# A change to a kernel

A Trainium2 kernel in Tile. Each change is traced through the code before it is run; then its result is given, and at the end why.

## The inputs

From the reference program:

~~~python
D_MODEL = 2048
BATCH = 1
SEQ = 256
DEPTH = 1
D_FF = 5632
EPS = 1e-6
SSM_WIDTH = 1024
SSM_GROUP = 16
SSM_GROUPS = SSM_WIDTH // SSM_GROUP
SSM_STATE = 64
DT_MIN = 1e-3
DT_MAX = 1e-1
N_HEADS = 16
N_KV = 4
HEADS_PER_KV = N_HEADS // N_KV
HEAD_DIM = 64
CMP_LEN = 32
CMP_STRIDE = 16
CMP_HID = 256
SEL_BLOCK = 64
N_SEL = 16
WINDOW = 512
Q_BLOCK = 128
SEL_FORCE = 1e4
NEG_INF = -1e30
N_BUCKETS = 32
MAX_DIST = 1024
Q_COLS = N_HEADS * HEAD_DIM
KV_COLS = N_KV * HEAD_DIM
NSA_GATE_COLS = 3 * N_HEADS
IN_COLS = SSM_WIDTH + Q_COLS + 6 * KV_COLS + NSA_GATE_COLS + 2 * D_MODEL
kernel_name = "hybrid_s5_nsa_macaron_block"
~~~

The reference program's inputs, by name, type and shape:

~~~text
x: float32 [1, 256, 2048]
ffn1_pre_g: float32 [1, 2048]
ffn1_w_gate: float32 [1, 2048, 5632]
ffn1_w_up: float32 [1, 2048, 5632]
ffn1_w_down: float32 [1, 5632, 2048]
ffn1_post_g: float32 [1, 2048]
mix_pre_g: float32 [1, 2048]
w_in: float32 [1, 2048, 7728]
ssm_a_re: float32 [1, 64, 64]
ssm_a_im: float32 [1, 64, 64]
ssm_log_dt: float32 [1, 64]
ssm_b_re: float32 [1, 64, 64, 16]
ssm_b_im: float32 [1, 64, 64, 16]
ssm_c_re: float32 [1, 64, 16, 64]
ssm_c_im: float32 [1, 64, 16, 64]
ssm_d: float32 [1, 1024]
ssm_glu_w1: float32 [1, 1024, 2048]
ssm_glu_w2: float32 [1, 1024, 2048]
cmp_pos: float32 [1, 32, 64]
cmp_k_w1: float32 [1, 2048, 256]
cmp_k_w2: float32 [1, 256, 64]
cmp_v_w1: float32 [1, 2048, 256]
cmp_v_w2: float32 [1, 256, 64]
nsa_w_o: float32 [1, 1024, 2048]
w_out: float32 [1, 2048, 2048]
mix_post_g: float32 [1, 2048]
ffn2_pre_g: float32 [1, 2048]
ffn2_w_gate: float32 [1, 2048, 5632]
ffn2_w_up: float32 [1, 2048, 5632]
ffn2_w_down: float32 [1, 5632, 2048]
ffn2_post_g: float32 [1, 2048]
rel_bias: float32 [32, 16]
~~~

## The kernel

This version passes the check below. Parts that the changes do not touch are left out, as marked.

~~~python
import math
import numpy as np
import concourse.bass as bass
import concourse.tile as tile
from concourse import bacc, mybir
from concourse.bass_utils import run_bass_kernel_spmd
F32 = mybir.dt.float32
F32R = mybir.dt.float32r
I32 = mybir.dt.int32
AF = mybir.ActivationFunctionType
ALU = mybir.AluOpType
AX = mybir.AxisListType
PSUM = bass.MemoryType.PSUM
DRAM = bass.MemoryType.DRAM
D = 2048
DFF = 5632
NT = 2
KD = D // 128
NBD = D // 512
KF = DFF // 128
NBF = DFF // 512
NQ = 8
EPS = 1e-6
NEG = -1e30
# ... lines 25 to 30 stand in the diff
LN2_LO = -2.12194440e-4
PI2_A = 6.28125
PI2_B = 0.0019350051879882812
PI2_C = 2 * math.pi - PI2_A - PI2_B
GELU_C = math.sqrt(2.0 / math.pi)
BUCKET_STARTS = list(range(16)) + [16, 21, 27, 35, 46, 59, 77, 99, 128, 166, 216, 256]
# ... lines 37 to 81 stand in the diff
    es = ExitStack()
    cp = es.enter_context(tc.tile_pool(name="const", bufs=1))
    st = es.enter_context(tc.tile_pool(name="stage", bufs=4))
    ap_ = es.enter_context(tc.tile_pool(name="act", bufs=1))
    wk = es.enter_context(tc.tile_pool(name="work", bufs=WORK_BUFS))
    dp = es.enter_context(tc.tile_pool(name="scratch", bufs=1, space=DRAM))
    ps = es.enter_context(tc.tile_pool(name="acc", bufs=4, space=PSUM))
    tp = es.enter_context(tc.tile_pool(name="tp", bufs=2, space=PSUM))
    xp = es.enter_context(tc.tile_pool(name="xp", bufs=2, space=PSUM))
    def work(dt=F32):
        return wk.tile([128, 512], dt, name="wk", tag="wk")
    ident = cp.tile([128, 128], F32, name="ident")
    G.memset(ident, 1.0)
    G.affine_select(out=ident, in_=ident, compare_op=ALU.is_equal, fill=0.0, base=0,
# ... lines 96 to 150 stand in the diff
        p = transpose4(nat)
        if gain is None:
            s = slice(4 * c, 4 * c + 4)
            S.activation(act_h[t][:, s, :], p, AF.Copy, scale=0.25)
            V.scalar_tensor_tensor(act_l[t][:, s, :], p, 0.25, act_h[t][:, s, :].bitcast(F32),
                                   op0=ALU.mult, op1=ALU.subtract)
            return
        for k in range(4):
            kk = 4 * c + k
            g = gains[:, gain, kk:kk + 1]
            S.activation(act_h[t][:, kk, :], p[:, k, :], AF.Copy, scale=g)
            V.scalar_tensor_tensor(act_l[t][:, kk, :], p[:, k, :], g, act_h[t][:, kk, :].bitcast(F32),
                                   op0=ALU.mult, op1=ALU.subtract)
    def square_sum(src, dst):
        j = work()
        S.activation(j, src, AF.Square, accum_out=dst)
    def rms_factor(sums, half, nm):
        f = 4.0 if half else 1.0
        s1 = cp.tile([128, 1], F32, name=nm + "s", tag=nm + "s")
        r = cp.tile([128, 1], F32, name=nm, tag=nm)
        V.tensor_reduce(s1, sums, axis=AX.X, op=ALU.add)
        V.tensor_scalar(s1, s1, f / D, f * EPS, op0=ALU.mult, op1=ALU.add)
        G.tensor_tensor(r, s1, mhalf, op=ALU.pow)
        return r
    def stats(nm):
        return [cp.tile([128, 4], F32, name=f"{nm}{t}", tag=f"{nm}{t}") for t in range(NT)]
    class Post:
        def __init__(self, gain_ap, half, resid, dst, nxt, nm):
# ... lines 179 to 245 stand in the diff
    coi2 = cp.tile([128, 2, 32], F32, name="coi2")
    a4r2 = cp.tile([128, 2, 32], F32, name="a4r2")
    a4i2 = cp.tile([128, 2, 32], F32, name="a4i2")
    def s5_params():
        w = work().rearrange("p (a b) -> p a b", b=32)
        w2 = work().rearrange("p (a b) -> p a b", b=32)
# ... lines 252 to 255 left out
        lr, li, ld = w[:, 0, :], w[:, 1, :], w[:, 2, :]
        dt, e1, mag = w[:, 3, :], w[:, 4, :], w[:, 5, :]
        t0, t1, t2, t3 = (w[:, 6 + i, :] for i in range(4))
# ... lines 259 to 288 left out
        S.activation(t2, t3, AF.Sin, scale=0.5)
        tt(t2, t2, t2, op=ALU.mult)
        ts(t2, t2, -2.0, None, op0=ALU.mult)
        tt(nre, mag, t2, op=ALU.mult)
        tt(nre, nre, e1, op=ALU.add)
        tt(nim, mag, t1, op=ALU.mult)
        ts(ar, nre, 1.0, None, op0=ALU.add)
# ... lines 296 to 298 left out
        tt(t1, li, li, op=ALU.mult)
        tt(t0, t0, t1, op=ALU.add)
        V.reciprocal(t0, t0)
        tt(t1, nre, lr, op=ALU.mult)
        tt(t2, nim, li, op=ALU.mult)
        tt(t1, t1, t2, op=ALU.add)
        tt(cor, t1, t0, op=ALU.mult)
        tt(t1, nim, lr, op=ALU.mult)
        tt(t2, nre, li, op=ALU.mult)
        tt(t1, t1, t2, op=ALU.subtract)
# ... lines 309 to 312 left out
        for step in range(2):
            orr = yr if step == 0 else a4r2[:, 0, :]
            oi = yi if step == 0 else a4i2[:, 1, :]
            tt(t0, xr, xr, op=ALU.mult)
            tt(t1, xi, xi, op=ALU.mult)
            tt(t2, xr, xi, op=ALU.mult)
            tt(orr, t0, t1, op=ALU.subtract)
            ts(oi, t2, 2.0, None, op0=ALU.mult)
# ... lines 321 to 326 stand in the diff
        w = work()
        w2 = work()
        nc.scalar.dma_start(w[:16, :32], a["rel_bias"])
        r = w2[:16, :384]
        G.memset(r[:, 256:384], -NEG)
        G.tensor_scalar(r[:, 240:256], w[:16, 16:32], -1.0, None, op0=ALU.mult)
        for b in range(16, 27):
            lo, hi = BUCKET_STARTS[b], BUCKET_STARTS[b + 1]
            G.tensor_scalar(r[:, 256 - hi:256 - lo], w[:16, 31 - b:32 - b].to_broadcast([16, hi - lo]),
                            -1.0, None, op0=ALU.mult)
        nc.scalar.dma_start(rb_one, r)
        nc.scalar.dma_start(rb_dram, rb_one.rearrange("(o h) m -> o (h m)", o=1).to_broadcast([128, 16 * 384]))
# ... lines 339 to 345 stand in the diff
        qT = mp.tile([128, NQ, 256], F32, name="qT")
        kT = mp.tile([128, 2, 2, 256], F32, name="kT")
        vN = mp.tile([128, NT, 512], F32, name="vN")
        kvc = mp.tile([128, 2, 4, 128], F32, name="kvc")
        gates = [mp.tile([128, 48], F32, name=f"gates{t}") for t in range(NT)]
        def tick(kk):
# ... lines 352 to 457 stand in the diff
            for i in range(4):
                for q in range(4):
                    S.activation(ys[32 * q:32 * q + 32, i, :], yp[32 * i:32 * i + 32, 0, 64 * q:64 * q + 64], AF.Copy)
            V.tensor_tensor(yf, yf, yp[:, 1, :], op=ALU.add)
            gelu2(yf, y2)
            oh = yth[:, ct].rearrange("p (n i) -> p i n", i=4)
            ol = ytl[:, ct].rearrange("p (n i) -> p i n", i=4)
            S.activation(oh, ys, AF.Copy, scale=0.5)
            V.scalar_tensor_tensor(ol, ys, 0.5, oh.bitcast(F32), op0=ALU.mult, op1=ALU.subtract)
        def gelu2(y, t):
            S.activation(t, y, AF.Square)
            V.tensor_scalar(t, t, GELU_C * 0.044715, GELU_C, op0=ALU.mult, op1=ALU.add)
            V.tensor_tensor(t, t, y, op=ALU.mult)
            S.activation(t, t, AF.Tanh)
# ... lines 472 to 479 stand in the diff
        for t in range(NT):
            p = transpose4(natural(acc, t))
# ... lines 482 to 488 stand in the diff
            for hf in range(2):
                for par in range(2):
                    for w in range(2):
                        S.activation(kvc[64 * par:64 * par + 64, w, hf::2, 64 * t:64 * t + 64],
                                     p[64 * hf:64 * hf + 64, w, :, :, par], AF.Copy)
        for b in range(2):
            acc = block(act, KD, tick=tick)
            for t in range(NT):
# ... lines 497 to 511 stand in the diff
        otl = npl.tile([128, NQ, 256], F32R, name="otl")
        tb = npl.tile([128, 16, 256], F32, name="tb")
        nc.scalar.dma_start(tb, bass.AP(tensor=rb_dram.tensor, offset=rb_dram.offset + 127,
                                        ap=[[16 * 384 - 1, 128], [384, 16], [1, 256]]))
        t31 = npl.tile([128, 1], F32, name="t31")
        G.memset(t31, 1.0)
        G.affine_select(out=t31, in_=t31, compare_op=ALU.is_ge, fill=0.0, base=-31,
                        pattern=[[0, 1]], channel_multiplier=1)
        pos = npl.tile([128, 16], F32, name="pos")
        nc.scalar.dma_start(pos, a["cmp_pos"])
        w2c = npl.tile([128, 2, 2, 64], F32, name="w2c")
        nc.scalar.dma_start(w2c, a["cmp_w2"])
        hid = npl.tile([128, 2, 2, 4, 32], F32, name="hid")
        G.memset(hid, 0.0)
# ... lines 526 to 547 stand in the diff
            for m in range(2):
                V.tensor_scalar(hid[:, w, m, :, 0:15], y[:, m], 0.5, None, op0=ALU.mult)
            if w == 0:
                kp = xp.tile([128, 2, 16], F32, name="xp", tag="xp")
                for hf in range(2):
# ... lines 553 to 556 left out
            else:
                vp = xp.tile([128, 64], F32, name="xp", tag="xp")
                for m in range(2):
                    T.matmul(vp, hid[:, 1, m].rearrange("p g i -> p (g i)"), w2c[:, 1, m, :],
                             start=m == 0, stop=m == 1)
                V.tensor_copy(vcN, vp)
# ... lines 563 to 569 stand in the diff
            for hf in range(2):
                hs = slice(64 * hf, 64 * hf + 64)
                sp = xp.tile([128, 8, 16], F32, name="xp", tag="xp")
                for j in range(4):
                    for aa in range(2):
                        T.matmul(sp[:, 2 * j + aa, :], qT[hs, 4 * aa + j, t * 128:(t + 1) * 128],
                                 kcT[hs, aa, :], start=True, stop=True)
# ... lines 577 to 583 stand in the diff
            V.tensor_reduce(sm_, pc, axis=AX.X, op=ALU.add)
            V.reciprocal(sm_, sm_)
            V.tensor_tensor(sm_, sm_, gates[t][:, 0:16], op=ALU.mult)
            if t == 0:
                V.tensor_scalar(sm_, sm_, t31, None, op0=ALU.mult)
            V.tensor_tensor(pc, pc, sm_.unsqueeze(2).to_broadcast([128, 16, ni]), op=ALU.mult)
            p = transpose4(pw)
            S.activation(pcT[t], p, AF.Copy)
        pieces = {}
        def probs(pr, t, hf):
            aa, j = pr // 4, pr % 4
            hd = 4 * j + 2 * aa + hf
            nk = 128 * (t + 1)
# ... lines 597 to 603 stand in the diff
            for b in range(2):
                V.tensor_tensor_reduce(out=P[:, b, :nk], in0=sp[:, b, :nk], in1=tb[:, hd, off:off + nk],
                                       op0=ALU.add, op1=ALU.min, scale=1.0, scalar=3e38,
                                       accum_out=sx[:, b:b + 1])
                S.activation(P[:, b, :nk], P[:, b, :nk], AF.Exp, scale=-1.0, bias=sx[:, b:b + 1],
                             accum_out=sx[:, 2 + b:3 + b])
            V.reciprocal(sx[:, 2:4], sx[:, 2:4])
# ... lines 611 to 630 stand in the diff
                        T.matmul(op[hs], vN[:, kb, 256 * b + 64 * g:256 * b + 64 * g + 64], pt[:, b, kb, :],
                                 start=b == 0 and kb == 0, stop=False, tile_position=(0, 64 * hf))
                T.matmul(op[hs], vcN[32 * g:32 * g + 32, :], pcT[t][32 * g:32 * g + 32, j, :],
                         start=False, stop=True, tile_position=(32 * g, 64 * hf))
            cs = slice(t * 128, (t + 1) * 128)
            S.activation(oth[:, pr, cs], op, AF.Copy)
# ... lines 637 to 641 left out
        for pr in range(NQ):
# ... lines 643 to 646 left out
        for nb in range(NBD):
            for ab in range(2):
                acc = block(act, KD, tick=tick)
                for t in range(NT):
                    w = work()
                    S.activation(w, acc[t], AF.Tanh, scale=rh[t])
# ... lines 653 to 659 stand in the diff
            return oth[:, kk, t * 128:(t + 1) * 128], otl[:, kk, t * 128:(t + 1) * 128]
        pend = []
        def tick2(kk):
            if kk == 4 and pend:
                pend.pop()()
        for nb in range(NBD):
            sg = {}
# ... lines 667 to 681 left out
            zo = block(olhs, 8)
            for t in range(NT):
                V.scalar_tensor_tensor(sg[1, t], sg[1, t], 1.0, zo[t], op0=ALU.add, op1=ALU.mult)
                V.scalar_tensor_tensor(w2[t], sg[1, t], 2.0, w2[t], op0=ALU.mult, op1=ALU.add)
            def fin(nb=nb, w2=w2):
                for t in range(NT):
# ... lines 688 to 721 stand in the diff
    w = w.reshape(k // (128 * group), group, 128, n // 512, 512)
    return np.ascontiguousarray(w.transpose(3, 0, 2, 1, 4)).reshape(-1, 128, group * 512)
def _merge(parts, nb):
    parts = [p.reshape(nb, -1, 128, 1024) for p in parts]
    return np.ascontiguousarray(np.concatenate(parts, axis=1)).reshape(-1, 128, 1024)
# ... lines 727 to 732 left out
def layout(i):
# ... lines 734 to 745 left out
    ssm, q, kc, vc, ks, vs, kw, vw, gn, ga, gb = (w[:, cut[j]:cut[j + 1]] for j in range(11))
# ... lines 747 to 751 left out
    d["w_in"] = _tiles(np.concatenate([ssm, ks, kw, vs, vw, kc, vc, q] + gg, axis=1))
# ... lines 753 to 756 left out
    d["w_mix"] = _merge([_tiles(f["ssm_glu_w2"]), _tiles(f["ssm_glu_w1"]), _tiles(wo)], NBD)
    d["w_out"] = _tiles(f["w_out"])
    st = lambda v: v.reshape(32, 2, 64).transpose(1, 2, 0).reshape(128, 32)
# ... lines 760 to 784 left out
~~~

## The check

Each version is built for the chip and then run in the instruction-level simulator with its race detector on. The run must end, and the outputs must be finite and agree with the reference within bounds. A version can fail by a data race, a semaphore race, a deadlock, NaN or inf, wrong values, a read of memory that it has not written, or a refusal by the build. The simulator fills memory that was never written with NaN and refuses most reads of bytes that still belong to an earlier tile. Tile gives a tile its slot at its first write; tiles of one tag take their slots in the order in which the code first writes them, while other ready work may be reordered; a deadlock over slots is found when the kernel is built.

## Change 1, to the kernel above

~~~diff
--- before.py
+++ after.py
@@ -25,6 +25,7 @@
 RAW_BUFS = 4
 SPLIT_BUFS = 4
 AHEAD = 2
+SCAN_ENGINE = lambda nc: nc.gpsimd
 WORK_BUFS = 12
 MAGIC = 12582912.0
 LN2_HI = 0.693359375
@@ -37,45 +38,49 @@
 class Stream:
     def __init__(self, tc, pool, items):
         self.nc = tc.nc
-        self.tc = tc
         self.pool = pool
         self.items = items
         self.raw = {}
         self.parts = {}
+        self.alloc = {}
         self.pos = 0
-        for i in range(min(RAW_BUFS, len(items))):
-            self._load(i)
-    def _load(self, i):
-        if i >= len(self.items) or i in self.raw:
-            return
-        ap, k, c = self.items[i]
-        t = self.pool.tile([128, 1024], F32, name="raw", tag="raw", bufs=RAW_BUFS)
-        self.nc.sync.dma_start(t[:, : k * c], ap)
-        self.raw[i] = t[:, : k * c].rearrange("p (k c) -> p k c", k=k)
-    def _split(self, i):
-        if i >= len(self.items) or i in self.parts:
-            return
+        self.loaded = 0
+        self.split = 0
+    def load(self, n):
+        while self.loaded < min(self.split + RAW_BUFS, n, len(self.items)):
+            ap, k, c, _ = self.items[self.loaded]
+            t = self.pool.tile([128, 1024], F32, name="raw", tag="raw", bufs=RAW_BUFS)
+            self.nc.sync.dma_start(t[:, : k * c], ap)
+            self.raw[self.loaded] = t[:, : k * c].rearrange("p (k c) -> p k c", k=k)
+            self.loaded += 1
+    def _split(self):
         nc = self.nc
-        ap, k, c = self.items[i]
-        r = self.raw[i]
-        h = self.pool.tile([128, 1024], F32R, name="hi", tag="hi", bufs=SPLIT_BUFS)
-        l = self.pool.tile([128, 1024], F32R, name="lo", tag="lo", bufs=SPLIT_BUFS)
-        h = h[:, : k * c].rearrange("p (k c) -> p k c", k=k)
-        l = l[:, : k * c].rearrange("p (k c) -> p k c", k=k)
+        i = self.split
+        ap, k, c, group = self.items[i]
+        if group is None:
+            hl = [self.pool.tile([128, 1024], F32R, name=n, tag=n, bufs=SPLIT_BUFS) for n in ("hi", "lo")]
+        elif group in self.alloc:
+            t = self.alloc[group]()
+            hl = [t[:, :1024], t[:, 1024:]]
+        else:
+            return False
+        r = self.raw.pop(i)
+        h, l = (x[:, : k * c].rearrange("p (k c) -> p k c", k=k) for x in hl)
         nc.scalar.activation(h, r, AF.Copy)
         nc.vector.tensor_tensor(l, r, h.bitcast(F32), op=ALU.subtract)
         self.parts[i] = (h, l)
-        self.raw[i] = None
+        self.split += 1
+        return True
     def next(self):
         i = self.pos
         self.pos += 1
-        for j in range(i, i + AHEAD + 1):
-            self._load(j)
-            self._split(j)
-        for j in range(i, i + AHEAD + RAW_BUFS + 1):
-            self._load(j)
+        while self.split < min(i + AHEAD + 1, len(self.items)):
+            self.load(i + RAW_BUFS + AHEAD + 1)
+            if not self._split():
+                break
+        self.load(i + RAW_BUFS + AHEAD + 1)
         return self.parts.pop(i)
-def body(tc, a, tap=None):
+def body(tc, a):
     from contextlib import ExitStack
     nc = tc.nc
     V, S, G, T = nc.vector, nc.scalar, nc.gpsimd, nc.tensor
@@ -96,55 +101,82 @@
                     pattern=[[-1, 128]], channel_multiplier=1)
     mhalf = cp.tile([128, 1], F32, name="mhalf")
     V.memset(mhalf, -0.5)
+    items = []
+    def queue(ap, first=None, last=None, n=None, k=2, c=512):
+        n = ap.shape[0] if n is None else n
+        for i in range(n):
+            group = first if i < 8 else last if i >= n - 8 else None
+            items.append((ap[i], k, c, group))
+    queue(a["ffn1_gu"], first="f1")
+    queue(a["ffn1_d"], last="l1")
+    queue(a["w_in"][0:56], first="f2")
+    items.append((a["w_gate"], KD, 48, None))
+    queue(a["w_in"][56:])
+    queue(a["w_mix"])
+    queue(a["w_out"], last="l2")
+    queue(a["ffn2_gu"], first="f3")
+    queue(a["ffn2_d"], last="l3")
+    stream = Stream(tc, st, items)
     xs = [[None] * 4 for _ in range(NT)]
-    for c in range(4):
-        for t in range(NT):
+    def load_x(t):
+        for c in range(4):
             xs[t][c] = work()
             nc.sync.dma_start(xs[t][c], a["x"][t * 128:(t + 1) * 128, c * 512:(c + 1) * 512])
+    load_x(0)
     gains = cp.tile([128, 3, KD], F32, name="gains")
     nc.scalar.dma_start(gains, a["gains"])
-    items = []
-    for nm in ("ffn1_gu", "ffn1_d"):
-        items += [(a[nm][i], 2, 512) for i in range(a[nm].shape[0])]
-    n_in = a["w_in"].shape[0]
-    items += [(a["w_in"][i], 2, 512) for i in range(56)]
-    items.append((a["w_gate"], KD, 48))
-    items += [(a["w_in"][i], 2, 512) for i in range(56, n_in)]
-    for nm in ("w_mix", "w_out", "ffn2_gu", "ffn2_d"):
-        items += [(a[nm][i], 2, 512) for i in range(a[nm].shape[0])]
-    stream = Stream(tc, st, items)
+    stream.load(2)
+    load_x(1)
+    stream.load(RAW_BUFS)
     background = []
     def pump(n=1):
         for _ in range(n):
             if background:
                 background.pop(0)()
-    def block(lhs, nk, width=512, tick=None):
+    def block(lhs, nk, width=512, tick=None, held=0, between=None):
         acc = [ps.tile([128, 512], F32, name="acc", tag="acc") for _ in range(NT)]
+        def products(parts, kk, t):
+            wh, wl = parts
+            for k in range(wh.shape[1]):
+                lh, ll = lhs(t, kk + k)
+                o = acc[t][:, :width]
+                T.matmul(o, lh, wh[:, k, :], start=kk + k == 0, stop=False)
+                T.matmul(o, lh, wl[:, k, :], start=False, stop=False)
+                T.matmul(o, ll, wh[:, k, :], start=False, stop=kk + k == nk - 1)
         kk = 0
+        kept = []
         while kk < nk:
-            wh, wl = stream.next()
-            n = wh.shape[1]
-            for k in range(n):
+            parts = stream.next()
+            if kk < nk - held:
                 for t in range(NT):
-                    lh, ll = lhs(t, kk)
-                    o = acc[t][:, :width]
-                    T.matmul(o, lh, wh[:, k, :], start=kk == 0, stop=False)
-                    T.matmul(o, lh, wl[:, k, :], start=False, stop=False)
-                    T.matmul(o, ll, wh[:, k, :], start=False, stop=kk == nk - 1)
-                kk += 1
+                    products(parts, kk, t)
+            else:
+                products(parts, kk, 0)
+                kept.append((parts, kk))
+            kk += parts[0].shape[1]
             if tick is not None:
                 tick(kk)
+        if held:
+            if between is not None:
+                between(acc)
+            for parts, k0 in kept:
+                products(parts, k0, 1)
         return acc
+    def keep(name):
+        pool = tc.tile_pool(name=name, bufs=1, reuse_waits="tile")
+        pl = pool.__enter__()
+        stream.alloc[name] = lambda: pl.tile([128, 2048], F32R, name="kept", tag="kept", bufs=8)
+        return pool
     def transpose4(src, cols=128, n=4):
         p = tp.tile([128, n, 128], F32, name="tp", tag="tp")
         for k in range(n):
             T.transpose(p[:, k, :], src[:, k * cols:(k + 1) * cols], ident)
         return p
-    act_h = act_l = None
-    def new_act():
-        nonlocal act_h, act_l
-        act_h = [ap_.tile([128, KD, 128], F32R, name=f"ah{t}", tag=f"ah{t}") for t in range(NT)]
-        act_l = [ap_.tile([128, KD, 128], F32R, name=f"al{t}", tag=f"al{t}") for t in range(NT)]
+    act_h = [None] * NT
+    act_l = [None] * NT
+    def new_act(t):
+        act_h[t] = ap_.tile([128, KD, 128], F32R, name=f"ah{t}", tag=f"ah{t}")
+        act_l[t] = ap_.tile([128, KD, 128], F32R, name=f"al{t}", tag=f"al{t}")
     def act(t, kk):
         return act_h[t][:, kk, :], act_l[t][:, kk, :]
     def to_act(nat, t, c, gain):
@@ -179,67 +211,110 @@
             self.g, self.half, self.resid, self.dst, self.nxt, self.nm = gain_ap, half, resid, dst, nxt, nm
             self.ss = stats("po" + nm)
             self.tmp = [[None] * 4 for _ in range(NT)]
-            self.r = None
-        def take(self, acc, nb):
-            gb = work()
-            nc.sync.dma_start(gb, self.g[0:1, nb * 512:(nb + 1) * 512].partition_broadcast(128))
+            self.r = [None] * NT
+            self.rn = [None] * NT
+            self.ssn = stats("pr" + nm)
+        def gain(self, nb):
+            self.gb = work()
+            nc.sync.dma_start(self.gb, self.g[0:1, nb * 512:(nb + 1) * 512].partition_broadcast(128))
+        def take(self, acc, nb, t):
+            square_sum(acc[t], self.ss[t][:, nb:nb + 1])
+            self.tmp[t][nb] = work()
+            V.tensor_tensor(self.tmp[t][nb], acc[t], self.gb, op=ALU.mult)
+        def steps(self, t):
+            if self.nxt is not None:
+                new_act(t)
+            self.r[t] = rms_factor(self.ss[t], self.half, f"rp{self.nm}{t}")
+            for c in range(4):
+                res = work()
+                rs = slice(t * 128, (t + 1) * 128)
+                cs = slice(c * 512, (c + 1) * 512)
+                nc.sync.dma_start(res, self.resid[rs, cs])
+                h = self.tmp[t][c]
+                V.scalar_tensor_tensor(h, h, self.r[t], res, op0=ALU.mult, op1=ALU.add)
+                nc.sync.dma_start(self.dst[rs, cs], h)
+                if self.nxt is not None:
+                    to_act(h, t, c, self.nxt)
+                    square_sum(h, self.ssn[t][:, c:c + 1])
+                yield
+            if self.nxt is not None:
+                self.rn[t] = rms_factor(self.ssn[t], False, f"rn{self.nm}{t}")
+    def run(gen):
+        for _ in gen:
+            pass
+    def project(lhs, nk, post, tick=None):
+        for nb in range(NBD):
+            post.gain(nb)
+            if nb < NBD - 1:
+                acc = block(lhs, nk, tick=tick)
+                post.take(acc, nb, 0)
+                post.take(acc, nb, 1)
+            else:
+                def between(acc):
+                    post.take(acc, nb, 0)
+                    run(post.steps(0))
+                acc = block(lhs, nk, tick=tick, held=16, between=between)
+                post.take(acc, nb, 1)
+        return post.steps(1)
+    def first_block(name, gen):
+        pool = keep(name)
+        def tick(kk):
+            next(gen, None)
+        acc = block(act, KD, held=KD, tick=tick, between=lambda acc: run(gen))
+        pool.__exit__(None, None, None)
+        return acc
+    def ffn(name, rr, gen, post, last, tables=False):
+        g0 = first_block(name, gen)
+        pools = []
+        def open_pool(nm):
+            pools.append(tc.tile_pool(name=nm, bufs=1, reuse_waits="tile"))
+            return pools[-1].__enter__()
+        hp = first_pool = open_pool("hTa")
+        pre = [None]
+        if tables:
+            pre[0] = tc.tile_pool(name="pre", bufs=1, reuse_waits="tile")
+            s5_tables(pre[0].__enter__())
+        hT = []
+        pend = []
+        def tick(kk):
+            if kk == 8 and pend:
+                pend.pop()()
+            pump()
+        def finish(nb, hs):
+            def f():
+                nonlocal hp
+                if nb == 8:
+                    if pre[0] is not None:
+                        pump(len(background))
+                        pre[0].__exit__(None, None, None)
+                    hp = open_pool("hTb")
+                x = hp.tile([128, NT, 2, 4, 128], F32R, name="hT", tag="hT", bufs=3 if nb >= 8 else 8)
+                hT.append(x)
+                for t in range(NT):
+                    p = transpose4(hs[t])
+                    S.activation(x[:, t, 0], p, AF.Copy)
+                    V.tensor_tensor(x[:, t, 1], p, x[:, t, 0].bitcast(F32), op=ALU.subtract)
+            return f
+        for nb in range(NBF):
+            g = g0 if nb == 0 else block(act, KD, tick=tick)
+            u = block(act, KD, tick=lambda kk: pump())
+            hs = []
             for t in range(NT):
-                square_sum(acc[t], self.ss[t][:, nb:nb + 1])
-                self.tmp[t][nb] = work()
-                V.tensor_tensor(self.tmp[t][nb], acc[t], gb, op=ALU.mult)
-        def finish(self):
-            if self.nxt is not None:
-                new_act()
-                ssn = stats("pr" + self.nm)
-            for t in range(NT):
-                r = rms_factor(self.ss[t], self.half, f"rp{self.nm}{t}")
-                for c in range(4):
-                    res = work()
-                    rs = slice(t * 128, (t + 1) * 128)
-                    cs = slice(c * 512, (c + 1) * 512)
-                    nc.sync.dma_start(res, self.resid[rs, cs])
-                    h = self.tmp[t][c]
-                    V.scalar_tensor_tensor(h, h, r, res, op0=ALU.mult, op1=ALU.add)
-                    nc.sync.dma_start(self.dst[rs, cs], h)
-                    if self.nxt is not None:
-                        to_act(h, t, c, self.nxt)
-                        square_sum(h, ssn[t][:, c:c + 1])
-            if self.nxt is not None:
-                return [rms_factor(ssn[t], False, f"rn{self.nm}{t}") for t in range(NT)]
-    def ffn(rr, post, extra=None):
-        with tc.tile_pool(name="hT", bufs=1, reuse_waits="tile") as hp:
-            hh = [hp.tile([128, KF, 128], F32R, name=f"hh{t}") for t in range(NT)]
-            hl = [hp.tile([128, KF, 128], F32R, name=f"hl{t}") for t in range(NT)]
-            pend = []
-            def tick(kk):
-                if kk == 8 and pend:
-                    pend.pop()()
-                pump()
-            def finish(nb, hs):
-                def f():
-                    s = slice(4 * nb, 4 * nb + 4)
-                    for t in range(NT):
-                        p = transpose4(hs[t])
-                        S.activation(hh[t][:, s, :], p, AF.Copy)
-                        V.tensor_tensor(hl[t][:, s, :], p, hh[t][:, s, :].bitcast(F32), op=ALU.subtract)
-                return f
-            for nb in range(NBF):
-                g = block(act, KD, tick=tick)
-                u = block(act, KD)
-                hs = []
-                for t in range(NT):
-                    sg = work()
-                    h = work()
-                    S.activation(sg, g[t], AF.Silu, scale=rr[t])
-                    V.scalar_tensor_tensor(h, u[t], rr[t], sg, op0=ALU.mult, op1=ALU.mult)
-                    hs.append(h)
-                pend.append(finish(nb, hs))
-                if extra is not None and nb == 0:
-                    extra()
-            for nb in range(NBD):
-                acc = block(lambda t, kk: (hh[t][:, kk, :], hl[t][:, kk, :]), KF, tick=tick)
-                post.take(acc, nb)
-            return post.finish()
+                sg = work()
+                h = work()
+                S.activation(sg, g[t], AF.Silu, scale=rr(t))
+                V.scalar_tensor_tensor(h, u[t], rr(t), sg, op0=ALU.mult, op1=ALU.mult)
+                hs.append(h)
+            pend.append(finish(nb, hs))
+        def lhs(t, kk):
+            x = hT[kk // 4]
+            return x[:, t, 0, kk % 4, :], x[:, t, 1, kk % 4, :]
+        stream.alloc[last] = lambda: first_pool.tile(
+            [128, NT, 2, 4, 128], F32R, name="hT", tag="hT", bufs=8).rearrange("p t h k c -> p (t h k c)")
+        gen2 = project(lhs, KF, post, tick=tick)
+        for p in reversed(pools):
+            p.__exit__(None, None, None)
+        return gen2
     ar = cp.tile([128, 32], F32, name="ar")
     ai2 = cp.tile([128, 2, 32], F32, name="ai2")
     cor = cp.tile([128, 32], F32, name="cor")
@@ -321,6 +396,77 @@
             xr, xi = yr, yi
         V.tensor_copy(a4r2[:, 1, :], a4r2[:, 0, :])
         ts(a4i2[:, 0, :], a4i2[:, 1, :], -1.0, None, op0=ALU.mult)
+    def bc(x, ct, two):
+        x = x[:, :, 4 * ct:4 * ct + 4] if two else x[:, 4 * ct:4 * ct + 4].unsqueeze(1).to_broadcast([128, 2, 4])
+        return x.unsqueeze(3).to_broadcast([128, 2, 4, 32])
+    in_dram = dp.tile([8, 128, 1024], F32, name="s5in")
+    out_dram = dp.tile([8, 128, 1536], F32, name="s5out")
+    def s5_tables(sp_):
+        dsk = sp_.tile([128, 8], F32, name="dsk")
+        nc.scalar.dma_start(dsk, a["ssm_d"])
+        hzs = [sp_.tile([128, 4, 128], F32, name=f"hz{i}") for i in range(2)]
+        for z in hzs:
+            G.memset(z, 0.0)
+        t12 = sp_.tile([128, 2, 2, 4, 32], F32, name="t12")
+        t1, t2 = t12[:, 0], t12[:, 1]
+        state = {}
+        def loads(ct):
+            for nm in ("b", "c"):
+                w = sp_.tile([128, 2, 4, 32], F32, name="ld", tag="ld" + nm, bufs=1)
+                nc.scalar.dma_start(w.rearrange("p r q c -> p (r q c)"), a["ssm_" + nm][ct])
+                state[nm] = w
+            state["bd"] = sp_.tile([128, 2, 4, 4, 32], F32, name="bd")
+            state["gb"] = sp_.tile([128, 2, 4, 5, 32], F32, name="gb")
+            b0, bd, gb = state["b"], state["bd"], state["gb"]
+            V.tensor_tensor(t1, b0, bc(cor, ct, False), op=ALU.mult)
+            V.tensor_tensor(t2, b0[:, ::-1], bc(coi2, ct, True), op=ALU.mult)
+            V.tensor_tensor(bd[:, :, :, 3, :], t1, t2, op=ALU.add)
+            V.tensor_copy(gb[:, 0, :, 0, :], state["c"][:, 0])
+            V.tensor_scalar(gb[:, 1, :, 0, :], state["c"][:, 1], -1.0, None, op0=ALU.mult)
+        def b_power(ct, j):
+            bd = state["bd"]
+            src = bd[:, :, :, j + 1, :]
+            V.tensor_tensor(t1, src, bc(ar, ct, False), op=ALU.mult)
+            V.tensor_tensor(t2, src[:, ::-1], bc(ai2, ct, True), op=ALU.mult)
+            V.tensor_tensor(bd[:, :, :, j, :], t1, t2, op=ALU.add)
+        def c_power(ct, k):
+            gb = state["gb"]
+            src = gb[:, :, :, k - 1, :]
+            V.tensor_tensor(t1, src, bc(ar, ct, False), op=ALU.mult)
+            V.tensor_tensor(t2, src[:, ::-1], bc(ai2, ct, True), op=ALU.mult)
+            V.tensor_tensor(gb[:, :, :, k, :], t1, t2, op=ALU.subtract)
+        def into(ct):
+            bt = sp_.tile([128, 2, 512], F32, name="bt")
+            for r in range(2):
+                p = transpose4(state["bd"][:, r].rearrange("p q j c -> p (q j c)"))
+                S.activation(bt[:, r], p, AF.Copy)
+            nc.scalar.dma_start(in_dram[ct], bt.rearrange("p r s -> p (r s)"))
+        def out_of(ct):
+            bd, gb = state["bd"], state["gb"]
+            hz = hzs[ct % 2]
+            hp = xp.tile([128, 4, 32], F32, name="xp", tag="xp")
+            for q in range(4):
+                for r in range(2):
+                    T.matmul(hp[32 * q:32 * q + 32], bd[:, r, q, 3, :],
+                             gb[:, r, q, 0:4, :], start=r == 0, stop=r == 1, tile_position=(0, 32 * q))
+            for q in range(4):
+                V.tensor_copy(hz[32 * q:32 * q + 32, :, 32 * q:32 * q + 32], hp[32 * q:32 * q + 32])
+            V.scalar_tensor_tensor(hz[:, 0, :], ident, dsk[:, ct:ct + 1], hz[:, 0, :],
+                                   op0=ALU.mult, op1=ALU.add)
+            od = out_dram[ct].rearrange("p (r q k) -> p r q k", r=3, q=4)
+            for r in range(2):
+                nc.scalar.dma_start(od[:, r], gb[:, r, :, 1:5, :].rearrange("p q k c -> p q (k c)"))
+            nc.scalar.dma_start(od[:, 2], hz)
+        background.append(s5_params)
+        background.append(bias_table)
+        for ct in range(8):
+            background.append(lambda ct=ct: loads(ct))
+            for j in (2, 1, 0):
+                background.append(lambda ct=ct, j=j: b_power(ct, j))
+            background.append(lambda ct=ct: into(ct))
+            for k in range(1, 5):
+                background.append(lambda ct=ct, k=k: c_power(ct, k))
+            background.append(lambda ct=ct: out_of(ct))
     rb_one = dp.tile([16, 384], F32, name="rb_one")
     rb_dram = dp.tile([128, 16 * 384], F32, name="rb")
     def bias_table():
@@ -339,7 +485,9 @@
     h1 = dp.tile([256, D], F32, name="h1")
     h2 = dp.tile([256, D], F32, name="h2")
     sig_dram = dp.tile([2 * 256, D], F32, name="sig")
-    def mixer(rr, post):
+    def mixer(name, rr, gen, post, last):
+        acc0 = first_block(name, gen)
+        es_mix = ExitStack()
         mp = es_mix.enter_context(tc.tile_pool(name="mix", bufs=1, reuse_waits="tile"))
         yth = mp.tile([128, 8, 256], F32R, name="yth")
         ytl = mp.tile([128, 8, 256], F32R, name="ytl")
@@ -352,106 +500,61 @@
             pump()
         def natural(acc, t):
             w = work()
-            S.activation(w, acc[t], AF.Copy, scale=rr[t])
+            S.activation(w, acc[t], AF.Copy, scale=rr(t))
             return w
         ssm = tc.tile_pool(name="ssm", bufs=1, reuse_waits="tile")
         sm = ssm.__enter__()
         uT = sm.tile([128, 8, 4, 64], F32, name="uT")
         urel = sm.tile([128, 8, 4, 64], F32, name="urel")
         st8 = sm.tile([128, 65, 2, 32], F32, name="st8")
-        bbk = sm.tile([128, 8, 2, 4, 32], F32, name="bbk")
-        hz = sm.tile([128, 4, 128], F32, name="hz")
-        dsk = sm.tile([128, 8], F32, name="dsk")
-        nc.scalar.dma_start(dsk, a["ssm_d"])
-        G.memset(hz, 0.0)
         G.memset(st8[:, 0, :, :], 0.0)
-        def big():
-            return sm.tile([128, 1280], F32, name="big", tag="big", bufs=3)
         for b in range(2):
-            acc = block(act, KD)
+            acc = acc0 if b == 0 else block(act, KD)
             for t in range(NT):
                 p = transpose4(natural(acc, t))
                 S.activation(uT[:, 4 * b:4 * b + 4, :, 32 * t:32 * t + 32],
                              p.rearrange("p c (n j) -> p c j n", j=4), AF.Copy)
             for j in range(4):
                 for q in range(4):
-                    G.tensor_copy(urel[32 * j:32 * j + 32, 4 * b:4 * b + 4, q, :],
-                                  uT[32 * q:32 * q + 32, 4 * b:4 * b + 4, j, :])
-        def bc(x, ct, two):
-            x = x[:, :, 4 * ct:4 * ct + 4] if two else x[:, 4 * ct:4 * ct + 4].unsqueeze(1).to_broadcast([128, 2, 4])
-            return x.unsqueeze(3).to_broadcast([128, 2, 4, 32])
+                    o = urel[32 * j:32 * j + 32, 4 * b:4 * b + 4, q, :]
+                    x = uT[32 * q:32 * q + 32, 4 * b:4 * b + 4, j, :]
+                    if b == 0:
+                        G.tensor_copy(o, x)
+                    else:
+                        S.activation(o, x, AF.Copy)
+        def table(src, n):
+            w = sm.tile([128, 1536], F32, name="tab", tag="tab", bufs=2)
+            nc.scalar.dma_start(w[:, :n], src)
+            return w
         def s5_in(ct):
-            w = work()
-            wv = w.rearrange("p (x r q c) -> p x r q c", x=2, r=2, q=4)
-            nc.scalar.dma_start(w[:, :256], a["ssm_b"][ct])
-            bd = big()[:, :1024].rearrange("p (r q j c) -> p r q j c", r=2, q=4, j=4)
-            t12 = work().rearrange("p (x r q c) -> p x r q c", x=2, r=2, q=4)
-            t1, t2 = t12[:, 0], t12[:, 1]
-            b0 = wv[:, 0]
-            bb = bbk[:, ct]
-            G.tensor_tensor(t1, b0, bc(cor, ct, False), op=ALU.mult)
-            G.tensor_tensor(t2, b0[:, ::-1], bc(coi2, ct, True), op=ALU.mult)
-            G.tensor_tensor(bb, t1, t2, op=ALU.add)
-            G.tensor_copy(bd[:, :, :, 3, :], bb)
-            for j in (2, 1, 0):
-                src = bd[:, :, :, j + 1, :]
-                G.tensor_tensor(t1, src, bc(ar, ct, False), op=ALU.mult)
-                G.tensor_tensor(t2, src[:, ::-1], bc(ai2, ct, True), op=ALU.mult)
-                G.tensor_tensor(bd[:, :, :, j, :], t1, t2, op=ALU.add)
-            bt = big()[:, :1024].rearrange("p (r q s) -> p r q s", r=2, q=4)
-            for r in range(2):
-                p = transpose4(bd[:, r].rearrange("p q j c -> p (q j c)"))
-                S.activation(bt[:, r], p, AF.Copy)
+            bt = table(in_dram[ct], 1024)[:, :1024].rearrange("p (r q s) -> p r q s", r=2, q=4)
             sp = xp.tile([128, 2, 4, 64], F32, name="xp", tag="xp")
             for r in range(2):
                 for q in range(4):
                     T.matmul(sp[:, r, q, :], bt[:, r, q, :], urel[:, ct, q, :], start=True, stop=True)
-            V.tensor_copy(st8[:, 1:65, :, 4 * ct:4 * ct + 4].rearrange("p n r q -> p r q n"), sp)
-        def scan(n0):
-            for n in range(n0, n0 + 8):
-                if n >= 64:
-                    break
+            S.activation(st8[:, 1:65, :, 4 * ct:4 * ct + 4].rearrange("p n r q -> p r q n"), sp, AF.Copy)
+        def scan(n0, n1):
+            for n in range(n0, n1):
                 w = sm.tile([128, 2, 2, 32], F32, name="sc", tag="sc", bufs=2)
                 x = st8[:, n]
                 y = st8[:, n + 1]
-                V.tensor_tensor(w[:, 0], x, a4r2, op=ALU.mult)
-                V.tensor_tensor(w[:, 1], x[:, ::-1], a4i2, op=ALU.mult)
-                V.tensor_tensor(y, y, w[:, 0], op=ALU.add)
-                V.tensor_tensor(y, y, w[:, 1], op=ALU.add)
+                E = SCAN_ENGINE(nc)
+                E.tensor_tensor(w[:, 0], x, a4r2, op=ALU.mult)
+                E.tensor_tensor(w[:, 1], x[:, ::-1], a4i2, op=ALU.mult)
+                E.tensor_tensor(y, y, w[:, 0], op=ALU.add)
+                E.tensor_tensor(y, y, w[:, 1], op=ALU.add)
         def s5_out(ct):
-            w = work()
-            cv = w[:, :256].rearrange("p (r q c) -> p r q c", r=2, q=4)
-            nc.scalar.dma_start(w[:, :256], a["ssm_c"][ct])
-            gb = big().rearrange("p (r q k c) -> p r q k c", r=2, q=4, k=5)
-            t12 = work().rearrange("p (x r q c) -> p x r q c", x=2, r=2, q=4)
-            t1, t2 = t12[:, 0], t12[:, 1]
-            G.tensor_copy(gb[:, 0, :, 0, :], cv[:, 0])
-            G.tensor_scalar(gb[:, 1, :, 0, :], cv[:, 1], -1.0, None, op0=ALU.mult)
-            for k in range(1, 5):
-                src = gb[:, :, :, k - 1, :]
-                G.tensor_tensor(t1, src, bc(ar, ct, False), op=ALU.mult)
-                G.tensor_tensor(t2, src[:, ::-1], bc(ai2, ct, True), op=ALU.mult)
-                G.tensor_tensor(gb[:, :, :, k, :], t1, t2, op=ALU.subtract)
-            hp = xp.tile([128, 4, 32], F32, name="xp", tag="xp")
-            for q in range(4):
-                for r in range(2):
-                    T.matmul(hp[32 * q:32 * q + 32], bbk[:, ct, r, q, :],
-                             gb[:, r, q, 0:4, :], start=r == 0, stop=r == 1,
-                             tile_position=(0, 32 * q))
-            for q in range(4):
-                V.tensor_copy(hz[32 * q:32 * q + 32, :, 32 * q:32 * q + 32], hp[32 * q:32 * q + 32])
-            V.scalar_tensor_tensor(hz[:, 0, :], ident, dsk[:, ct:ct + 1], hz[:, 0, :],
-                                   op0=ALU.mult, op1=ALU.add)
+            tab = table(out_dram[ct], 1536).rearrange("p (r q k) -> p r q k", r=3, q=4)
             yp = xp.tile([128, 2, 256], F32, name="xp", tag="xp")
             for q in range(4):
                 for r in range(2):
-                    T.matmul(yp[:, 0, 64 * q:64 * q + 64], gb[:, r, q, 1:5, :].rearrange("p k c -> p (k c)"),
+                    T.matmul(yp[:, 0, 64 * q:64 * q + 64], tab[:, r, q, :],
                              st8[:, 0:64, r, 4 * ct + q], start=r == 0, stop=r == 1)
             uf = uT[:, ct].rearrange("p j n -> p (j n)")
             for tau in range(4):
-                T.matmul(yp[:, 1, 64 * tau:256], hz[:, tau, :], uf[:, 0:256 - 64 * tau],
+                T.matmul(yp[:, 1, 64 * tau:256], tab[:, 2, tau, :], uf[:, 0:256 - 64 * tau],
                          start=tau == 0, stop=tau == 3)
-            yw = work()
+            yw = sm.tile([128, 512], F32, name="yw", tag="yw", bufs=2)
             ys = yw[:, :256].rearrange("p (i n) -> p i n", i=4)
             yf = yw[:, :256]
             y2 = yw[:, 256:]
@@ -472,8 +575,8 @@
             V.scalar_tensor_tensor(y, t, 1.0, y, op0=ALU.add, op1=ALU.mult)
         for ct in range(8):
             background.append(lambda ct=ct: s5_in(ct))
-        for n0 in range(0, 64, 8):
-            background.append(lambda n0=n0: scan(n0))
+        for n0 in range(0, 64, 4):
+            background.append(lambda n0=n0: scan(n0, n0 + 4))
         for ct in range(8):
             background.append(lambda ct=ct: s5_out(ct))
         acc = block(act, KD, tick=tick)
@@ -482,7 +585,7 @@
             S.activation(kT[:, :, :, t * 128:(t + 1) * 128], p.rearrange("p (w a) s -> p w a s", w=2), AF.Copy)
         acc = block(act, KD, tick=tick)
         for t in range(NT):
-            S.activation(vN[:, t, :], acc[t], AF.Copy, scale=rr[t])
+            S.activation(vN[:, t, :], acc[t], AF.Copy, scale=rr(t))
         acc = block(act, KD, tick=tick)
         for t in range(NT):
             p = transpose4(natural(acc, t)).rearrange("p (w a) (m x) -> p w a m x", w=2, x=2)
@@ -497,15 +600,12 @@
                 p = transpose4(natural(acc, t))
                 S.activation(qT[:, 4 * b:4 * b + 4, t * 128:(t + 1) * 128], p, AF.Copy, scale=-0.125)
         pump(len(background))
-        if tap:
-            tap("st8", st8)
         ssm.__exit__(None, None, None)
+        rh = [rr_half(rr(t), f"rh{t}") for t in range(NT)]
         acc = block(act, KD, width=48)
         for t in range(NT):
-            th = rr_half(rr[t], f"rh{t}")
-            S.activation(gates[t], acc[t][:, :48], AF.Tanh, scale=th)
+            S.activation(gates[t], acc[t][:, :48], AF.Tanh, scale=rh[t])
             V.tensor_scalar(gates[t], gates[t], 0.5, 0.5, op0=ALU.mult, op1=ALU.add)
-        rh = [rr_half(rr[t], f"rh{t}") for t in range(NT)]
         nsa = tc.tile_pool(name="nsa", bufs=1, reuse_waits="tile")
         npl = nsa.__enter__()
         oth = npl.tile([128, NQ, 256], F32R, name="oth")
@@ -526,22 +626,24 @@
         kcT = npl.tile([128, 2, 16], F32, name="kcT")
         vcN = npl.tile([128, 64], F32, name="vcN")
         pcT = [npl.tile([128, 4, 128], F32, name=f"pcT{t}") for t in range(NT)]
+        def four():
+            return npl.tile([128, 1024], F32, name="four", tag="four", bufs=5)
         def compress(w):
-            flat = npl.tile([128, 16, 4, 15], F32, name="flat", tag="flat", bufs=1)
+            flat = four()[:, :960].rearrange("p (k g i) -> p k g i", k=16, g=4)
             k0 = kvc[:, w]
             src = bass.AP(tensor=k0.tensor, offset=k0.offset, ap=[list(k0.ap[0]), [1, 16], [128, 4], [8, 15]])
             G.tensor_tensor(flat, src, pos.unsqueeze(2).unsqueeze(3).to_broadcast([128, 16, 4, 15]), op=ALU.add)
             hp = xp.tile([128, 2, 4, 15], F32, name="xp", tag="xp")
             ws = []
             for c in range(4):
-                wt = npl.tile([128, 4, 256], F32, name="cw", tag="cw", bufs=4)
+                wt = four().rearrange("p (k m) -> p k m", k=4)
                 nc.scalar.dma_start(wt, a["cmp_w1"][w, c])
                 ws.append(wt)
             for m in range(2):
                 for kt in range(16):
                     T.matmul(hp[:, m], ws[kt // 4][:, kt % 4, m * 128:m * 128 + 128], flat[:, kt],
                              start=kt == 0, stop=kt == 15)
-            hw = work()
+            hw = npl.tile([128, 512], F32, name="two", tag="two", bufs=1)
             y = hw[:, 0:120].rearrange("p (m g i) -> p m g i", m=2, g=4)
             V.tensor_copy(hw[:, 0:120], hp.rearrange("p m g i -> p (m g i)"))
             gelu2(hw[:, 0:120], hw[:, 128:248])
@@ -563,7 +665,8 @@
         def cmp_branch(t):
             ni = 15 if t else 7
             off = 31 if t else 159
-            xw = work()
+            xw = four()
+            pw = xw[:, 512:]
             x = xw[:, :256].rearrange("p (h i) -> p h i", h=16)[:, :, :ni]
             mn = xw[:, 256:272]
             sm_ = xw[:, 272:288]
@@ -577,7 +680,6 @@
                 V.tensor_tensor(x[:, hf::2], sp[:, :, :ni], tb[:, hf::2, off:off + 16 * ni - 15:16], op=ALU.add)
             V.tensor_reduce(mn, x, axis=AX.X, op=ALU.min)
             V.tensor_tensor(x, x, mn.unsqueeze(2).to_broadcast([128, 16, ni]), op=ALU.subtract)
-            pw = work()
             G.memset(pw, 0.0)
             pc = pw.rearrange("p (h i) -> p h i", h=16)[:, :, :ni]
             S.activation(pc, x, AF.Exp, scale=-1.0)
@@ -597,7 +699,9 @@
             off = 0 if t else 128
             hs = slice(64 * hf, 64 * hf + 64)
             sp = xp.tile([128, 2, 256], F32, name="xp", tag="xp")
-            P = work().rearrange("p (b s) -> p b s", b=2)
+            if hf == 0:
+                pieces[pr, t] = four().rearrange("p (h b s) -> p h b s", h=2, b=2)
+            P = pieces[pr, t][:, hf]
             sx = npl.tile([128, 4], F32, name="sx", tag="sx", bufs=4)
             for b in range(2):
                 T.matmul(sp[:, b, :nk], qT[hs, pr, t * 128:(t + 1) * 128], kT[hs, b, aa, :nk], start=True, stop=True)
@@ -611,20 +715,21 @@
             V.tensor_tensor(sx[:, 2:4], sx[:, 2:4], gates[t][:, 16 + hd:48:16], op=ALU.mult)
             for b in range(2):
                 G.tensor_scalar(P[:, b, :nk], P[:, b, :nk], sx[:, 2 + b:3 + b], None, op0=ALU.mult)
-            pieces[pr, t, hf] = P
         def values(pr, t):
             aa, j = pr // 4, pr % 4
             op = xp.tile([128, 128], F32, name="xp", tag="xp")
+            PP = pieces.pop((pr, t))
+            pts = four().rearrange("p (h b k s) -> p h b k s", h=2, b=2, k=2)
             for hf in range(2):
                 g = 2 * aa + hf
                 hs = slice(64 * hf, 64 * hf + 64)
-                P = pieces.pop((pr, t, hf))
+                P = PP[:, hf]
                 p = tp.tile([128, 2, 2, 128], F32, name="tp", tag="tp")
                 nb = t + 1
                 for b in range(2):
                     for kb in range(nb):
                         T.transpose(p[:, b, kb, :], P[:, b, kb * 128:(kb + 1) * 128], ident)
-                pt = work().rearrange("p (b k s) -> p b k s", b=2, k=2)
+                pt = pts[:, hf]
                 V.tensor_copy(pt[:, :, :nb], p[:, :, :nb])
                 for b in range(2):
                     for kb in range(nb):
@@ -653,7 +758,8 @@
                     nc.sync.dma_start(sig_dram[ab * 256 + t * 128:ab * 256 + (t + 1) * 128,
                                                nb * 512:(nb + 1) * 512], w)
         pump(len(background))
-        new_act()
+        for t in range(NT):
+            new_act(t)
         def ylhs(t, kk):
             return yth[:, kk, t * 128:(t + 1) * 128], ytl[:, kk, t * 128:(t + 1) * 128]
         def olhs(t, kk):
@@ -688,34 +794,33 @@
                     to_act(w2[t], t, nb, None)
             pend.append(fin)
         pend.pop()()
-        for nb in range(NBD):
-            acc = block(act, KD)
-            post.take(acc, nb)
-        if tap:
-            for nm, x in (("yth", yth), ("ytl", ytl), ("oth", oth), ("otl", otl), ("ah0", act_h[0]), ("al0", act_l[0]), ("ah1", act_h[1]), ("al1", act_l[1])):
-                tap(nm, x)
         nsa.__exit__(None, None, None)
-        return post.finish()
+        es_mix.close()
+        pool = keep(last)
+        gen2 = project(act, KD, post)
+        pool.__exit__(None, None, None)
+        return gen2
     def rr_half(r, nm):
         h = cp.tile([128, 1], F32, name=nm, tag=nm)
         V.tensor_scalar(h, r, 0.5, None, op0=ALU.mult)
         return h
-    new_act()
     ss0 = stats("ss0")
-    for c in range(4):
-        for t in range(NT):
+    r0 = [None] * NT
+    def first_x(t):
+        new_act(t)
+        for c in range(4):
             to_act(xs[t][c], t, c, 0)
-    for t in range(NT):
+            yield
         for c in range(4):
             square_sum(xs[t][c], ss0[t][:, c:c + 1])
-    r0 = [rms_factor(ss0[t], False, f"r0{t}") for t in range(NT)]
-    def extra():
-        s5_params()
-        bias_table()
-    r1 = ffn(r0, Post(a["ffn1_post_g"], True, a["x"], h1, 1, "a"), extra=extra)
-    with ExitStack() as es_mix:
-        r2 = mixer(r1, Post(a["mix_post_g"], False, h1, h2, 2, "b"))
-    ffn(r2, Post(a["ffn2_post_g"], True, h2, a["out"], None, "c"))
+        r0[t] = rms_factor(ss0[t], False, f"r0{t}")
+    run(first_x(0))
+    post1 = Post(a["ffn1_post_g"], True, a["x"], h1, 1, "a")
+    post2 = Post(a["mix_post_g"], False, h1, h2, 2, "b")
+    post3 = Post(a["ffn2_post_g"], True, h2, a["out"], None, "c")
+    gen = ffn("f1", lambda t: r0[t], first_x(1), post1, "l1", tables=True)
+    gen = mixer("f2", lambda t: post1.rn[t], gen, post2, "l2")
+    run(ffn("f3", lambda t: post2.rn[t], gen, post3, "l3"))
     es.close()
 def _tiles(w, group=2):
     k, n = w.shape
~~~

### Trace

1. The hunks, in order.
 - `SCAN_ENGINE` is added; it names GpSimd.
 - `Stream` counts `loaded` and `split`. Items carry a group, and grouped items split into tiles from `self.alloc`.
 - `block` gains `held` and `between`. `keep` opens a pool with 8 "kept" tiles of 8 KiB. `new_act` works per t.
 - `Post` becomes `gain`, `take` and the generator `steps`; `project`, `first_block` and a new `ffn` follow. hT is 8 tiles in "hTa" and 3 in "hTb".
 - `s5_tables` builds the S5 tables in the background and stores them in `in_dram` and `out_dram`.
 - The mixer reads those tables back. Some copies move to ScalarE and the scan moves to GpSimd.
 - The nsa pool gets tag "four" (5 slots) and tag "two" (1 slot).
 - The tail drives everything through generators.

2. Stream counters. First call: i=0, split=0. `load(7)` is bounded by `split + RAW_BUFS`, so items 0 to 3 load; item 0 splits, then 1 and 2. At each `_split`, loaded exceeds split, so `self.raw.pop(i)` finds its tile. When a group has no allocator, `_split` returns False and the loop breaks. Could `self.parts.pop(i)` then miss? `first_block` calls `keep(name)` before `block`; `ffn` sets `stream.alloc[last]` before `project`; the mixer calls `keep(last)` before its `project`. Each group has its allocator before its first `next`.

3. Group counts. `first_block` holds KD=16, which is 8 items of two k, matching `i < 8`. `ffn1_d` has 4 × 22 = 88 items. The last block starts at 66; kk below 28 takes 14 items, so held items are 80 to 87, which is `i >= n - 8`. `w_out` has 32 items, held 24 to 31. The w_gate item has 16 k of 48 columns, 768 of 1024, and runs with held=0.

4. Products. `start=kk + k == 0` and `stop=kk + k == nk - 1` fall once per t, in the acc tile of that t. Held products for t=1 use the same kk values afterwards. In the mixer `between` runs `new_act(0)` before those products, but they call `lhs(1, ...)`, and `act_h[1]` is replaced only by `steps(1)`. In `first_block` the t=1 products follow `run(gen)`, so they see the new `act_h[1]`. `rr(1)` is read after that, and `rn[1]` is set when the generator ends.

5. Does the held group of `ffn` deadlock in hTa? The pool has 8 slots holding hT[0..7]. Held tiles 0 to 6 take the slots of hT[0..6], whose last reads are kk 0 to 27 for both t. Held tile 7 (kk=42) needs one more slot: hT[7] is read at kk 28 to 31, and held tile 0 at kk 28 and 29, for t=0 and t=1. The t=1 reads are traced after t=0 at kk=42, so in pure code order tile 7 would wait on matmuls behind its own reader.

6. Continuing that. The t=1 matmuls for kk=28 and 30 write `acc[1]` and read held tiles 0 and 1 and hT[7]. No data edge ties them to `acc[0]` at kk=42 or to `between`. Same-tag first writes are fixed in code order; other ready work may move ahead. With tile 7 blocked, those matmuls are ready, run, and free a slot. The dependency graph has no cycle. This rests on the scheduler taking them, and is the tightest point.

7. Work slots, 12 of them. In the last project block, six tmp tiles and gb stand. `between` adds a junk tile and tmp[0][3], then res and junk tiles by turns: 8 held, 4 rotating. gb is released by `take(acc, nb, 1)`, after which nothing earlier waits on it.

8. hT lifetime. nb 0 to 7 go to hTa; `finish(8)` first empties background, closes "pre" and opens "hTb", last in first out. `finish(10)` pops at kk==8 of the first project block, before kk=40 reads hT[10]. Background has 2 + 8·10 = 82 entries, and well over 82 pumps come before that point.

9. S5 tables. `loads(ct)` writes bd index 3; `b_power` 2, 1, 0 each read j+1; `c_power` 1 to 4 read k-1. `s5_params` is queued first, so `cor`, `coi2`, `ar` and `ai2` are written before use. hz is zeroed, and the 32×32 blocks, which contain the diagonal, are overwritten before `ident` times `dsk` is added. `od` is filled in r=0, 1, 2, that is 1536 columns, all that `table(out_dram[ct], 1536)` reads. `in_dram[ct]` gets 1024, read as 1024.

10. Shape in `into`: `S.activation(bt[:, r], p, AF.Copy)` writes [128, 512] from p of [128, 4, 128]. Both sides run 512 fp32 contiguously, and the order agrees with the later (q s) view. Values are right; whether the builder demands equal ranks is not shown by any printed line, and the Trainium skill does not say. This stays as a build risk.

11. Engines. No moved op gives GpSimd a PSUM operand: the scan touches st8, sc and a4 tiles, all SBUF, which meets the rule on the Trainium skill's PSUM page (PSUM — Partial Sum Buffer). The st8 copy out of PSUM goes to ScalarE. The urel copies for b=1 shift whole quadrants, 32 partitions at a time. `scan` for n=0..3 up to n=60..63 covers all 64 steps, writing st8[64] last.

12. Tag "four". `compress` needs flat plus four weight tiles at once, exactly 5; the second call waits on slots freed by the first's matmuls. `cmp_branch` takes one, with pw in columns 512 to 1023, zeroed. `probs` takes one per (pr, t) and `values` one more. The order of those calls lies in left-out lines; up to four pieces ahead of a `values` would still fit.

13. Space in the nsa phase, bytes per partition. Stage 49152, act 32768, work 24576, const about 3296: 109792. Mix: 3·8192 + 3·4096 + 384 = 37248. Nsa: oth, otl and tb 32768; small tiles 3552; pcT 4096; four 20480; two 2048; sx 128: 63072. Sum 210112, against about 208 KiB = 212992 usable on the Trainium skill's SBUF page (SBUF — State Buffer). About 2880 remain; const or nsa tiles in left-out lines could use some. The ffn phase is near 192 KiB with "pre", and less during the kept blocks.

14. PSUM: acc 4, tp 2 and xp 2 tiles give 8 banks. The four column groups in `out_of` start in different quadrants, so their `start` flags do not clear one another.

15. Weighing. No certain fault was found. The riskiest new access is held tile 7 waiting for a slot in hTa; it closes because `products(parts, k0, 1)` for kk=28 and 30 needs nothing from kk=42. Remaining risks are a slot deadlock there, then a build refusal over the `bt` shape or the thin space margin. A pass is the forecast.

Verdict before the run: it passes the check (chance of passing: 69 in 100).

### Result

The version passed the check.

## Why change 1 passed

A near version read memory that it had not written, or went out of bounds:

~~~text
RuntimeError: Attempt to read data for sbuf tensor ah1_11952 (id: 1832) accessed memory that's potentially conflicting with
  - ah1_10367 (line 178, 
~~~

From that version to this one:

~~~diff
--- before.py
+++ after.py
@@ -173,9 +173,9 @@
             T.transpose(p[:, k, :], src[:, k * cols:(k + 1) * cols], ident)
         return p
-    act_h = act_l = None
-    def new_act():
-        nonlocal act_h, act_l
-        act_h = [ap_.tile([128, KD, 128], F32R, name=f"ah{t}", tag=f"ah{t}") for t in range(NT)]
-        act_l = [ap_.tile([128, KD, 128], F32R, name=f"al{t}", tag=f"al{t}") for t in range(NT)]
+    act_h = [None] * NT
+    act_l = [None] * NT
+    def new_act(t):
+        act_h[t] = ap_.tile([128, KD, 128], F32R, name=f"ah{t}", tag=f"ah{t}")
+        act_l[t] = ap_.tile([128, KD, 128], F32R, name=f"al{t}", tag=f"al{t}")
     def act(t, kk):
         return act_h[t][:, kk, :], act_l[t][:, kk, :]
@@ -214,5 +214,5 @@
             self.r = [None] * NT
             self.rn = [None] * NT
-            self.ssn = None
+            self.ssn = stats("pr" + nm)
         def gain(self, nb):
             self.gb = work()
@@ -223,7 +223,6 @@
             V.tensor_tensor(self.tmp[t][nb], acc[t], self.gb, op=ALU.mult)
         def steps(self, t):
-            if self.nxt is not None and self.ssn is None:
-                new_act()
-                self.ssn = stats("pr" + self.nm)
+            if self.nxt is not None:
+                new_act(t)
             self.r[t] = rms_factor(self.ss[t], self.half, f"rp{self.nm}{t}")
             for c in range(4):
@@ -760,5 +759,6 @@
                                                nb * 512:(nb + 1) * 512], w)
         pump(len(background))
-        new_act()
+        for t in range(NT):
+            new_act(t)
         def ylhs(t, kk):
             return yth[:, kk, t * 128:(t + 1) * 128], ytl[:, kk, t * 128:(t + 1) * 128]
@@ -805,8 +805,8 @@
         V.tensor_scalar(h, r, 0.5, None, op0=ALU.mult)
         return h
-    new_act()
     ss0 = stats("ss0")
     r0 = [None] * NT
     def first_x(t):
+        new_act(t)
         for c in range(4):
             to_act(xs[t][c], t, c, 0)
~~~

The easiest place to break is the last block of the mixer's `project(act, KD, post)`. With `held=16` and `KD` 16, every t=1 product waits until `between` has run `run(post.steps(0))`. Only then does `products(parts, k0, 1)` call `lhs(1, ...)`, where `lhs` is `act`, which looks up `act_h[1]` at that moment. In this version `steps(0)` calls `new_act(t)` with t=0, so `act_h[1]` still names the mixed activations that `fin` wrote through `to_act`. It is replaced when `steps(1)` starts, inside the next `first_block`, after the held products are traced.

In the near version the `new_act()` call in `steps` was guarded by `self.ssn is None`, so the first call, for t=0, ran a `new_act()` that rebound both t. The held t=1 products would then read a fresh `ah1` tile that nothing had yet written, in the one slot of its tag. The message names two `ah1` tiles, one read while its bytes conflict with the earlier one. As printed, it does not name the reading instruction; of the printed reads of `act_h[1]`, only the held t=1 products of the mixer's last block come after a `new_act()` and before the writes to the new tile, since both `ffn` calls project from `hT` and `first_block` runs its generator before its t=1 products. The rule is the check's own: most reads of bytes that still belong to an earlier tile are refused.

On a chip. No chip run of this version is shown, and a pass in the simulator leaves that open.

The trace in hindsight. The forecast was right. Step 4 decided it: it found that `between` runs `new_act(0)` and leaves `act_h[1]` alone.

False words:
- Step 2, "items 0 to 3 load", placed in the first `next`: `stream.load(2)` and `stream.load(RAW_BUFS)` had already loaded them.
- Step 4, "replaced only by `steps(1)`": `first_x(1)` and the mixer's loop over `new_act(t)` replace it too, both before these products.

Step 13 leaves out the largest printed `ffn` total: 109792 + 65536 + 24576 = 199904 bytes with `hTb` open, which fits.

The pass settles for the build and simulator the slot doubt of steps 5 and 6, the `bt` shape and the space margin. Steps 12 and 13 rested partly on left-out lines.

To carry over. When work for one row tile is deferred past a callback that starts the next phase, check which tile each late-evaluated name such as `act_h[1]` refers to when the deferred code runs, and that the callback replaces only the half already consumed.
